# A change to a kernel

A Trainium2 kernel in raw Bass. Each change is traced through the code before it is run; then its result is given, and at the end why.

## The inputs

From the reference program:

~~~python
D_MODEL = 1024
BATCH = 1
SEQ = 512
DEPTH = 1
CHUNK = 64
QBLOCK = 128
A_HEADS = 8
A_HEAD_DIM = 64
A_WIDTH = A_HEADS * A_HEAD_DIM
KV_RANK = 128
IDX_HEADS = 8
IDX_DIM = 64
IDX_TOPK_MAX = 256
IDX_W_SCALE = (IDX_HEADS ** -0.5) * (IDX_DIM ** -0.5)
ATTN_SCALE = A_HEAD_DIM ** -0.5
NUM_BUCKETS = 32
MAX_DISTANCE = 128
B_HEADS = 4
B_KEY_DIM = 128
B_VAL_DIM = 128
B_WIDTH = B_HEADS * B_VAL_DIM
B_FDIM = B_HEADS * B_KEY_DIM
COL_AQ = A_WIDTH
COL_CKV = KV_RANK
COL_IQ = IDX_HEADS * IDX_DIM
COL_IK = IDX_DIM
COL_IW = IDX_HEADS
COL_HQ = B_FDIM
COL_HF = B_FDIM
COL_HI = B_WIDTH
COL_HG = B_WIDTH
IN_WIDTH = COL_AQ + COL_CKV + COL_IQ + COL_IK + COL_IW + COL_HQ + COL_HF + COL_HI + COL_HG
N_EXPERTS = 64
TOP_K = 8
N_GROUPS = 8
TOPK_GROUPS = 4
EXPERT_DIM = 256
SHARED_DIM = 256
ROUTED_SCALE = 2.5
MOE_BLOCK = 512
DEEPNORM_ALPHA = (2 * DEPTH) ** 0.25
DEEPNORM_BETA = (8 * DEPTH) ** -0.25
kernel_name = "hybrid_dsa_hgrn2_moe_deepnorm_adaln"
def setup_inputs(seed: int = 0) -> dict:
    key = jax.random.key(seed)
    ks = jax.random.split(key, 26)
    L, D = DEPTH, D_MODEL
    nrm = jax.random.normal
    f32 = jnp.float32
    return {
        "x": nrm(ks[0], (BATCH, SEQ, D), f32),
        "c": nrm(ks[1], (BATCH, D), f32),
        "w_ada": nrm(ks[2], (L, D, 6 * D), f32) * (0.1 * D ** -0.5),
        "b_ada": nrm(ks[3], (L, 6 * D), f32) * 0.02,
        "w_in": nrm(ks[4], (L, D, IN_WIDTH), f32) * D ** -0.5,
        "kv_norm_g": 1.0 + 0.02 * nrm(ks[5], (L, KV_RANK), f32),
        "w_uk": nrm(ks[6], (L, A_HEADS, A_HEAD_DIM, KV_RANK), f32) * KV_RANK ** -0.5,
        "w_uv": nrm(ks[7], (L, A_HEADS, KV_RANK, A_HEAD_DIM), f32) * (DEEPNORM_BETA * KV_RANK ** -0.5),
        "rel_bias": nrm(ks[8], (NUM_BUCKETS, A_HEADS), f32) * 0.5,
        "hgrn_lb": nrm(ks[9], (L, B_FDIM), f32),
        "gnorm_g": 1.0 + 0.02 * nrm(ks[10], (L, B_VAL_DIM), f32),
        "w_out": nrm(ks[11], (L, D, D), f32) * (DEEPNORM_BETA * D ** -0.5),
        "ln1_g": 1.0 + 0.02 * nrm(ks[12], (L, D), f32),
        "ln1_b": 0.02 * nrm(ks[13], (L, D), f32),
        "w_router": nrm(ks[14], (L, D, N_EXPERTS), f32) * D ** -0.5,
        "router_bias": 0.01 * nrm(ks[15], (L, N_EXPERTS), f32),
        "w_gate": nrm(ks[16], (L, N_EXPERTS, D, EXPERT_DIM), f32) * D ** -0.5,
        "w_up": nrm(ks[17], (L, N_EXPERTS, D, EXPERT_DIM), f32) * D ** -0.5,
        "w_down": nrm(ks[18], (L, N_EXPERTS, EXPERT_DIM, D), f32) * (DEEPNORM_BETA * EXPERT_DIM ** -0.5),
        "ws_gate": nrm(ks[19], (L, D, SHARED_DIM), f32) * D ** -0.5,
        "ws_up": nrm(ks[20], (L, D, SHARED_DIM), f32) * D ** -0.5,
        "ws_down": nrm(ks[21], (L, SHARED_DIM, D), f32) * (DEEPNORM_BETA * SHARED_DIM ** -0.5),
        "ln2_g": 1.0 + 0.02 * nrm(ks[22], (L, D), f32),
        "ln2_b": 0.02 * nrm(ks[23], (L, D), f32),
    }
def setup_inputs(seed=0):
    import zlib
    import numpy as np
    out = dict(_drawn_inputs(seed))
    spreads = {}
    factors = {'kv_norm_g': 5.013, 'gnorm_g': 2.901, 'ln2_g': 2.823, 'ln2_b': 2.909}
    for name, (base, spread) in spreads.items():
        noise = np.random.default_rng([zlib.crc32(name.encode()), seed]).standard_normal(out[name].shape)
        drawn = base * np.exp(spread * noise) if base else spread * noise
        out[name] = __import__('jax').numpy.asarray(drawn.astype(out[name].dtype))
    for name, factor in factors.items():
        out[name] = (out[name] * factor).astype(out[name].dtype)
    return out
~~~

## The kernel

This version passes the check below. Parts that the changes do not touch are left out, as marked.

~~~python
from contextlib import ExitStack
import concourse.bass as bass
import numpy as np
from concourse import mybir
F32 = mybir.dt.float32
BF16 = mybir.dt.bfloat16
F32R = mybir.dt.float32r
I32 = mybir.dt.int32
ALU = mybir.AluOpType
ACT = mybir.ActivationFunctionType
AX_X = mybir.AxisListType.X
P = 128
T, D = 512, 1024
NT = T // P
KD = D // P
# ... lines 16 to 18 left out
NE, ED, NG, TG, EK = 64, 256, 8, 4, 8
KF = ED // P
# ... lines 21 to 25 left out
FILL = -3.0e38
TAKEN = -3.4e38
RING = 4
W = 512
NBIAS = 640
# ... lines 31 to 36 stand in the diff
    out = [(s // (2 * m) == t // (2 * m)) & (s % (2 * m) < m) & (t % (2 * m) >= m) for m in LEVELS]
    return np.stack(out + [s == t], 1).astype(np.uint8).reshape(P, -1)
def bucket_onehot():
    starts = [8, 12, 16, 23, 32, 46, 64, 91]
    out = np.zeros((32, NBIAS), np.float32)
# ... lines 42 to 51 left out
def build(nc, x, c, w_ada, b_ada, w_in, kv_norm_g, w_uk, w_uv, rel_bias, hgrn_lb, gnorm_g, w_out,
          ln1_g, ln1_b, w_router, router_bias, w_gate, w_up, w_down, ws_gate, ws_up, ws_down,
          ln2_g, ln2_b, out):
# ... lines 55 to 65 left out
    u2_d = nc.dram_tensor("u2_rows", (T, D), F32).ap()
    y_d = nc.dram_tensor("expert_rows", (T * EK + P, D), F32).ap()
    with ExitStack() as ctx:
        def sb(name, shape, dt=F32, at=ctx):
            return at.enter_context(nc.sbuf_tensor(name, shape, dt))
        def sem(name):
            return ctx.enter_context(nc.semaphore(name))
        ps = [ctx.enter_context(nc.psum_tensor(f"ps{i}", [P, 512], F32)) for i in range(8)]
# ... lines 74 to 78 left out
        trib = sb("trib", [P, P], BF16)
        slot_row = sb("slot_row", [P, P])
        tok = sb("tok", [P, NT, 2], BF16)
        fk = sb("fk", [P, 2, HB * T])
        with ExitStack() as over:
# ... lines 84 to 89 stand in the diff
        stat = sb("stat", [P, 64])
        kT, qT = fk[:, 0, :], fk[:, 1, :]
        x1 = fk[:].rearrange("p a (b d) -> p (a b) d", d=D)
        mods = vg[:].rearrange("p t a n -> p (t a n)").rearrange("p (m d) -> p m d", d=D)
        lnrow = aqT[:].rearrange("p a t -> p (a t)").rearrange("p (m d) -> p m d", d=D)
        trunk = ctx.enter_context(ExitStack())
# ... lines 96 to 99 left out
        big1 = sb("big1", [P, 4, 1024], at=trunk)
# ... lines 101 to 121 left out
        vg4, fk4, ring1, ring2, ring3 = [a.rearrange("p j n -> p (j n)").rearrange("p (j n) -> p j n", n=D)
# ... lines 123 to 134 left out
        state = ya
        q_lat = uT
        biasT = big2[:].rearrange("p a (b n) -> p (a b) n", n=512)
        PT = big1[:].rearrange("p a (h n) -> p a h n", n=P)
        yaT = iqT
# ... lines 140 to 153 stand in the diff
        sel1 = sb("sel1", [P, 2, NT, P], BF16)
        gates = sb("gates", [P, NT, NE])
        akey = sb("akey", [P, NT, NE])
        posr = sb("posr", [P, NT, MAXPASS * NE + 8])
        idx = sb("idx", [P, 4], I32)
# ... lines 159 to 162 left out
        rt = sb("rt", [P, 6, NT * NE])
        grp = sb("grp", [P, NT * 8 * 12])
        maskb = sb("maskb", [P, NT, NE], BF16)
        nit = sb("nit", [1, 2], I32)
        SHARED = 1
        u2T = wx[:].rearrange("p u a n -> p (u a n)")[:, RING * KD * W:(RING + 1) * KD * W].rearrange("p (b n) -> p b n", n=T)
# ... lines 169 to 237 left out
        ln_loaded = sem("ln_loaded")
# ... lines 239 to 241 left out
        x1_ready = sem("x1_ready")
# ... lines 243 to 245 left out
        v_seq = sem("v_seq")
        a_seq = sem("a_seq")
        p_seq = sem("p_seq")
        class Steps:
            def __init__(self, eng, own):
                self.eng, self.own, self.n = eng, own, 0
# ... lines 252 to 254 left out
            def wait(self):
                self.eng.wait_ge(self.own, self.n)
        units = [("ada", [(0, 0, 4)]), ("ada", [(0, 4, 8)]), ("ada", [(D, 0, 4)]), ("ada", [(D, 4, 6), (D, 6, 8)])]
# ... lines 258 to 262 left out
        for n, (kind, parts) in enumerate(units):
            filled[n % RING] += 16 * (1 if kind == "ada" else len(parts))
            full_at.append(filled[n % RING])
# ... lines 266 to 270 left out
        def unit_full(eng, n):
            eng.wait_ge(ring_full[n % RING], full_at[n])
        def unit_free(eng, n):
            if units[n][0] == "ada":
                eng.wait_ge(ada_used, used_before[n][0])
            else:
                eng.wait_ge(z_done, used_before[n][1])
# ... lines 278 to 283 left out
        def normalise(dve, step, r, dst, t):
# ... lines 285 to 295 left out
            step(dve.tensor_scalar(r, r, stat[:, 16:17], stat[:, 34:35], ALU.subtract, ALU.mult))
            step.wait()
        NB = UNROLL * 6
# ... lines 299 to 306 left out
        route_ready = sem("route_ready")
        tri8_ready = sem("tri8_ready")
        gu_done = sem("gu_done")
        silu_ready = sem("silu_ready")
        h_ready = sem("h_ready")
# ... lines 312 to 316 left out
        y2_done = sem("y2_done")
# ... lines 318 to 325 left out
        idx_ready = sem("idx_ready")
        xg_zero = sem("xg_zero")
        gathered = [sem(f"gathered{i}") for i in range(2)]
        xt2_done = sem("xt2_done")
# ... lines 330 to 335 stand in the diff
        yg_summed = sem("yg_summed")
        diag_ready = sem("diag_ready")
        tile_taken = sem("tile_taken")
        scale_ready = sem("scale_ready")
# ... lines 340 to 342 left out
        out_stored = sem("out_stored")
        tri8 = sb("tri8", [P, 64])
        cnt = sb("cnt", [P, MAXPASS, NE])
        base = sb("base", [P, MAXPASS, NE])
# ... lines 347 to 353 stand in the diff
        wu_v = w_up[0].rearrange("e (p j) n -> e p (j n)", j=KD)
        wd_v = w_down[0].rearrange("e (p j) n -> e p (j n)", j=KF)
        VIRT = NT
        def slot_weights(s):
# ... lines 358 to 363 stand in the diff
        def steps(eng):
            eng.wait_ge(route_ready, 1)
            return eng.value_load(nit[0:1, 0:1], min_val=NE, max_val=MAXPASS * NE)
        def sync_tail(sp):
            sp.wait_ge(rows_used, ROWS)
            for dst, src in zip(flat_weights(SHARED), (ws_gate[0], ws_up[0], ws_down[0])):
                j = KD if src.shape[0] == D else KF
                sp.dma_start(dst, src.rearrange("(p j) n -> p (j n)", j=j)).then_inc(shared_loaded, 16)
            def load(s, e, parts=range(3)):
# ... lines 373 to 388 stand in the diff
            for b_ in range(2):
                sp.wait_ge(gathered[b_], 16)
            load(1, 1, (0, 1))
            load(2, 2, (2,))
            load(3, 3, (0,))
            sp.wait_ge(y2_done, VIRT)
            load(1, 1, (2,))
            n_steps = steps(sp)
# ... lines 397 to 401 left out
            def first_row(col):
                return sp.value_load(base_i[0:1, bass.ds(col, 1)], min_val=0, max_val=T * EK)
            n16 = sp.snap(n_steps * 16)
            with sp.Fori(0, n_steps - UNROLL, UNROLL) as i:
                i16 = sp.snap(i * 16)
                for u in range(UNROLL):
                    done = sp.snap(i + (VIRT + u + 1))
                    stored = sp.snap(i16 + (u + 4) * 16)
                    row = first_row(i + u)
                    e = sp.snap((i + (UNROLL + u)) % NE)
                    sp.wait_ge(gu_done, done)
                    load(u, e, (0, 1))
                    sp.wait_ge(y2_done, done)
                    load(u, e, (2,))
                    store(u, row, done, stored)
            for u in range(UNROLL):
                done = sp.snap(n_steps + (VIRT + u + 1 - UNROLL))
                row = first_row(n_steps + (u - UNROLL))
# ... lines 420 to 425 stand in the diff
                else:
                    sp.wait_ge(last_out, 1)
                sp.dma_start(out_t[:, t, :], x1[:, t, :]).then_inc(out_stored, 16)
            sp.wait_ge(out_stored, 16 * NT)
        def pool_tail(pool):
# ... lines 431 to 438 left out
            pool.memset(posr[:, :, MAXPASS * NE:], -1.0e6).then_inc(xg_zero, 1)
# ... lines 440 to 451 left out
            n_steps = steps(pool)
            last, zero = pool.alloc_register("last_row"), pool.alloc_register("row_zero")
            pool.reg_mov(zero, 0)
            def expert(i, u):
                pool.wait_ge(idx_ready, i + (u + 3))
                pool.reg_add(last, zero, T - 1)
                gather((u + 2) % 4, u % 2, last)
            for u in range(UNROLL):
                expert(0, u)
                pool.wait_ge(y2_left, VIRT)
                pool.wait_ge(y2_right, VIRT)
# ... lines 463 to 466 left out
            with pool.Fori(UNROLL, n_steps, UNROLL) as i:
                for u in range(UNROLL):
                    expert(i, u)
            pool.wait_ge(y_stored, 16 * n_steps + 64)
# ... lines 471 to 477 stand in the diff
                    t, k = (m - NB) // EK, (m - NB) % EK
                    if k < ON_DVE:
                        pool.wait_ge(yg_added, t + 1)
                    else:
                        pool.wait_ge(yg_summed, ON_PE * t + (k - ON_DVE) // 2 * 2 + 2)
                pool.indirect_dma_start(out=yg[:, m % NB, :], out_offset=None, in_=y_d[0:T * EK, :],
                                        in_offset=bass.IndirectOffsetOnAxis(ap=slot8i[:, m:m + 1], axis=0),
                                        bounds_check=last, oob_is_err=False).then_inc(yg_loaded[m % NB // 2], 16)
# ... lines 486 to 491 stand in the diff
                act.wait_ge(gu_done, n + 1)
                if not isinstance(n, int) or n >= 2:
                    act.wait_ge(ht_done, n - 1)
                act.activation(hs[:, u % 2, :], ps[u % 2][:, 0:ED], ACT.Silu).then_inc(silu_ready, 1)
            def turned(n, u):
                act.wait_ge(ht_done, n + 1)
                if not isinstance(n, int) or n >= 2:
                    act.wait_ge(y2_done, n - 1)
                act.activation(hT_hi[:, u % 2, :, :], ps[4][:, 0:ED].rearrange("p (j n) -> p j n", n=P),
                               ACT.Copy).then_inc(ht_ready, 1)
            def shared_out(t):
                act.wait_ge(y2_done, t + 1)
                act.wait_ge(u2_stored[0], 32)
                act.wait_ge(u2_stored[1], 32)
                act.activation(acc[:, t, 0:512], ps[6][:], ACT.Copy).then_inc(y2_left, 1)
                act.activation(acc[:, t, 512:1024], ps[7][:], ACT.Copy).then_inc(y2_right, 1)
            silu_gate(0, 0)
            silu_gate(1, 1)
            turned(0, 0)
# ... lines 511 to 540 stand in the diff
                        act.wait_ge(yg_summed, d - DIAGS + 1)
                    g = t * EK + ON_DVE + d % ON_PE
                    act.activation(diag[:, d % DIAGS, :], ident[:], ACT.Copy, scale=gate8[:, g:g + 1]).then_inc(diag_ready, 1)
            act.wait_ge(gu_done, n_steps + VIRT)
            act.wait_ge(xt2_dve, n_steps + 1)
            act.wait_ge(xt2_act, n_steps + 1)
# ... lines 547 to 558 left out
        def pe_tail(pe, turn_u2, router):
            def gate_up(n, u, s, lhs):
                if not isinstance(n, int) or n >= 2:
                    pe.wait_ge(h_ready, n - 1)
                for k, w in enumerate(slot_weights(s)[0:2]):
# ... lines 564 to 569 stand in the diff
                if not isinstance(n, int) or n >= 1:
                    pe.wait_ge(ht_lo_ready, n)
                for j in range(KF):
                    mm = pe.transpose(ps[4][:, j * P:(j + 1) * P], hs[:, u % 2, j::KF], ident[:])
                mm.then_inc(ht_done, 1)
            def down(n, u, s, weights):
                pe.wait_ge(ht_lo_ready, n + 1)
                pe.wait_ge(wd_ready, weights)
                if not isinstance(n, int) or n >= 1:
                    pe.wait_ge(y2_left, n)
                    pe.wait_ge(y2_right, n)
                hi, lo = (w[:].rearrange("p (j n) -> p j n", j=KF) for w in (wd_hi, wd_lo[s]))
                passes = [(a, w, j) for j in range(KF) for a, w in ((hT_hi, hi), (hT_hi, lo), (hT_lo, hi))]
                for half in range(2):
                    for k, (a, w, j) in enumerate(passes):
                        mm = pe.matmul(ps[6 + half][:], a[:, u % 2, j, :], w[:, j, half * 512:half * 512 + 512],
                                       start=(k == 0), stop=(k == len(passes) - 1))
                mm.then_inc(y2_done, 1)
            def places():
                pe.wait_ge(mask_ready, 1)
                for t in range(NT):
                    for q in range(t):
                        pe.matmul(ps[2][:, t * NE:(t + 1) * NE], onesb[:], maskb[:, q, :], start=(q == 0), stop=False)
                    pe.matmul(ps[2][:, t * NE:(t + 1) * NE], trib[:], maskb[:, t, :], start=(t == 0), stop=True)
                for t in range(NT):
                    mm = pe.matmul(ps[3][:, 0:NE], onesb[:], maskb[:, t, :], start=(t == 0), stop=(t == NT - 1))
                mm.then_inc(pos_done, 1)
            def tokens_of(n, k):
                pe.wait_ge(hot_ready, n + 1)
                if not isinstance(n, int) or n >= 1:
# ... lines 600 to 603 left out
            def turn_rows(buf):
# ... lines 605 to 607 left out
                mm.then_inc(xt2_done, 1)
            def shared_gate_up(t, first=0, last=2 * KD):
                if first == 0 and t >= 2:
                    pe.wait_ge(h_ready, t - 1)
                for m in range(first, last):
                    k, j = m // KD, m % KD
                    mm = pe.matmul(ps[t % 2][:, k * ED:(k + 1) * ED], u2T[:, j, t * P:(t + 1) * P],
                                   slot_weights(SHARED)[k][:, j, :], start=(j == 0), stop=(j == KD - 1))
                if last == 2 * KD:
                    mm.then_inc(gu_done, 1)
# ... lines 618 to 634 left out
            down(2, 2, SHARED, 1)
            pe.wait_ge(gathered[0], 16)
            turn_rows(0)
            turn_h(3, 3)
            down(3, 3, SHARED, 1)
# ... lines 640 to 649 stand in the diff
                    down(i + (VIRT + u - 1), u - 1, (u - 1) % UNROLL, i + (u + 1))
                turn_h(i + (VIRT + u), u)
            for u in range(UNROLL):
                expert(0, u)
            with pe.Fori(UNROLL, n_steps, UNROLL) as i:
                for u in range(UNROLL):
                    expert(i, u)
            down(n_steps + (VIRT - 1), UNROLL - 1, UNROLL - 1, n_steps + 1)
            pe.wait_ge(xt2_act, n_steps + 1)
            pe.wait_ge(xt2_dve, n_steps + 1)
            for t in range(NT):
                if t >= 2:
                    pe.wait_ge(tile_taken, t - 1)
                for k in range(ON_DVE, EK):
# ... lines 664 to 666 left out
                    for half in range(2):
                        mm = pe.matmul(ps[2 * (t % 2) + half][:], diag[:, d % DIAGS, :],
                                       yg[:, m % NB, half * 512:half * 512 + 512], start=(k == ON_DVE), stop=(k == EK - 1))
                    mm.then_inc(yg_summed, 1)
        def dve_tail(dve, step):
# ... lines 672 to 675 left out
                step.wait()
            def gate_times_up(n, u):
                dve.wait_ge(silu_ready, n + 1)
                dve.tensor_tensor(hs[:, u % 2, :], hs[:, u % 2, :], ps[u % 2][:, ED:2 * ED], ALU.mult).then_inc(h_ready, 1)
            def weights_low(s, n):
# ... lines 681 to 686 stand in the diff
                                  hT_hi[:, u % 2, :, :].bitcast(F32), ALU.subtract).then_inc(ht_lo_ready, 1)
            weights_low(SHARED, 1)
            dve.wait_ge(rout_exp, 1)
            dve.wait_ge(tri8_ready, 2)
            seq(dve.tensor_scalar(sc, sc, 1.0, None, ALU.add))
            seq(dve.reciprocal(sc, sc))
            seq(dve.tensor_tensor(sel.rearrange("p (t e) -> p t e", e=NE), sc.rearrange("p (t e) -> p t e", e=NE),
                                  rbias[:].unsqueeze(1).broadcast_to([P, NT, NE]), ALU.add))
            for g in range(G):
                step(dve.max(grp[:, 8 * g:8 * g + 8], sel[:, 8 * g:8 * g + 8]))
            step.wait()
            seq(dve.tensor_tensor(gs[:, 0:G], grp[:, 0:8 * G:8], grp[:, 1:8 * G:8], ALU.add))
            gate_times_up(0, 0)
            g4 = gs[:, 0:G].rearrange("p (t g) -> p t g", g=NG)
            other = g4.unsqueeze(2).broadcast_to([P, NT, NG, NG])
            this = g4.unsqueeze(3).broadcast_to([P, NT, NG, NG])
# ... lines 703 to 705 left out
            seq(dve.tensor_tensor(tmp2.rearrange("p (t n) -> p t n", n=NG * NG), tmp2.rearrange("p (t n) -> p t n", n=NG * NG),
                                  tri8[:].unsqueeze(1).broadcast_to([P, NT, NG * NG]), ALU.mult))
            seq(dve.tensor_tensor(tmp, tmp, tmp2, ALU.add))
            seq(dve.tensor_reduce(gs[:, G:2 * G], tmp.rearrange("p (g h) -> p g h", h=NG), AX_X, ALU.add))
            seq(dve.tensor_scalar(gs[:, 2 * G:3 * G], gs[:, G:2 * G], float(TG), None, ALU.is_lt))
            seq(dve.tensor_scalar(gs[:, 3 * G:4 * G], gs[:, 2 * G:3 * G], -1.0, -FILL, ALU.add, ALU.mult))
            grouped = lambda a: a.rearrange("p (g e) -> p g e", e=8)
            seq(dve.tensor_tensor(grouped(sel), grouped(sel), gs[:, 2 * G:3 * G].unsqueeze(2).broadcast_to([P, G, 8]), ALU.mult))
            seq(dve.tensor_tensor(grouped(sel), grouped(sel), gs[:, 3 * G:4 * G].unsqueeze(2).broadcast_to([P, G, 8]), ALU.add))
            for t in range(NT):
                step(dve.max(grp[:, 8 * t:8 * t + 8], sel[:, t * NE:(t + 1) * NE]))
            step.wait()
            for t in range(NT):
                step(dve.match_replace(sel[:, t * NE:(t + 1) * NE], grp[:, 8 * t:8 * t + 8], sel[:, t * NE:(t + 1) * NE], TAKEN))
# ... lines 720 to 722 left out
            turned_low(0, 0)
# ... lines 724 to 726 left out
            e_rows = lambda a: a.unsqueeze(1).broadcast_to([P, NT, NE])
            by_e = lambda a: a.rearrange("p (t e) -> p t e", e=NE)
            SHIFT = 1.0e6
            def shifted_places():
                dve.wait_ge(pos_done, 1)
                dve.wait_ge(xg_zero, 3)
                seq(dve.scalar_tensor_tensor(out=tmp2, in0=m_, scalar=SHIFT, in1=ps[2][:, 0:NT * NE], op0=ALU.mult, op1=ALU.add))
                seq(dve.tensor_scalar(posr[:, :, 0:NE], by_e(tmp2), -SHIFT, None, ALU.add))
            def counts():
                for r in range(MAXPASS):
                    step(dve.tensor_scalar(cnt[:, r, :], ps[3][:, 0:NE], float(-P * r), 0.0, ALU.add, ALU.max))
                seq(dve.tensor_reduce(grp[0:1, 40:41], ps[3][0:1, 0:NE], AX_X, ALU.max))
            def passes():
                for r in range(1, MAXPASS):
                    step(dve.tensor_scalar(posr[:, :, r * NE:(r + 1) * NE], by_e(tmp2), -SHIFT - P * r, None, ALU.add))
                seq(dve.tensor_scalar(cnt[:], cnt[:], float(P), None, ALU.min))
                seq(dve.tensor_copy(grow[:], ones[:, 0:1].broadcast_to([P, MAXPASS * NE])))
                seq(dve.tensor_tensor_scan(flat(base), grow[:], flat(cnt), 0.0, ALU.mult, ALU.add))
                seq(dve.tensor_tensor(flat(base), flat(base), flat(cnt), ALU.subtract))
                seq(dve.tensor_copy(base_i[:], base[0:1].rearrange("p r e -> p (r e)")))
                seq(dve.tensor_scalar(grp[0:1, 41:42], grp[0:1, 40:41], float(P), None, ALU.is_gt))
                for k in (2, 3):
                    seq(dve.tensor_scalar(grp[0:1, 42:43], grp[0:1, 40:41], float(k * P), None, ALU.is_gt))
                    seq(dve.tensor_tensor(grp[0:1, 41:42], grp[0:1, 41:42], grp[0:1, 42:43], ALU.add))
                dve.tensor_scalar(nit[0:1, 0:1], grp[0:1, 41:42], float(NE), float(NE), ALU.mult, ALU.add).then_inc(route_ready, 1)
            def gate_values():
                seq(dve.tensor_tensor(gf, sc, m_, ALU.mult))
                seq(dve.tensor_reduce(grp[:, 32:36], gates[:], AX_X, ALU.add))
                seq(dve.reciprocal(grp[:, 36:40], grp[:, 32:36]))
                seq(dve.scalar_tensor_tensor(out=gates[:], in0=gates[:], scalar=ROUTED_SCALE,
                                             in1=grp[:, 36:40].unsqueeze(2).broadcast_to([P, NT, NE]), op0=ALU.mult, op1=ALU.mult))
            def slot_keys():
                seq(dve.scalar_tensor_tensor(out=by_e(tmp), in0=by_e(tmp2), scalar=1.0 - SHIFT, in1=e_rows(base[:, 0, :]),
                                             op0=ALU.add, op1=ALU.add))
                for r in range(1, MAXPASS):
                    seq(dve.tensor_tensor(cnt[:, 0, :], base[:, r, :], base[:, r - 1, :], ALU.subtract))
                    seq(dve.tensor_scalar(cnt[:, 0, :], cnt[:, 0, :], float(-P), None, ALU.add))
# ... lines 764 to 767 left out
            def output_slots(tiles):
                for t in tiles:
                    seq(dve.max(slot8[:, t, :], akey[:, t, :]))
                    seq(dve.tensor_scalar(slot8i[:, t * EK:(t + 1) * EK], slot8[:, t, :], -1.0, None, ALU.add))
                    hit = rt[:, 4:6, :].rearrange("p a n -> p (a n)").rearrange("p (k e) -> p k e", e=NE)
                    seq(dve.tensor_tensor(hit, akey[:, t, :].unsqueeze(1).broadcast_to([P, EK, NE]),
                                          slot8[:, t, :].unsqueeze(2).broadcast_to([P, EK, NE]), ALU.is_equal))
                    seq(dve.tensor_tensor(hit, hit, gates[:, t, :].unsqueeze(1).broadcast_to([P, EK, NE]), ALU.mult))
                    seq(dve.tensor_reduce(gate8[:, t * EK:(t + 1) * EK], hit, AX_X, ALU.add))
            def one_hots(n, col, k):
                if not isinstance(n, int) or n >= 2:
                    dve.wait_ge(idx_done, n - 1)
                dve.tensor_tensor(sel1[:, k % 2, :, :], slot_row[:].unsqueeze(1).broadcast_to([P, NT, P]),
                                  col.broadcast_to([P, NT, P]), ALU.is_equal).then_inc(hot_ready, 1)
            def indices(n, k):
                dve.wait_ge(idx_done, n + 1)
                dve.tensor_scalar(low[:, k % 2:k % 2 + 1], ps[5][:, 1:2], float(OOB), None, ALU.add).then_inc(low_ready, 1)
# ... lines 785 to 788 left out
            one_hots(1, posr[:, :, 1:2], 1)
            counts()
            indices(0, 0)
            turned_low(1, 1)
            indices(1, 1)
# ... lines 794 to 805 stand in the diff
                dve.wait_ge(y2_done, i + (VIRT + u + 1))
# ... lines 807 to 830 stand in the diff
                dve.wait_ge(r_std, NT + t + 1)
                seq(dve.reciprocal(st[:, 14:15], st[:, 15:16]))
                dve.scalar_tensor_tensor(out=st[:, 13:14], in0=st[:, 12:13], scalar=-1.0, in1=st[:, 14:15],
                                         op0=ALU.mult, op1=ALU.mult).then_inc(scale_ready, 1)
            dve.wait_ge(sum_ready, NT)
            dve.wait_ge(ln_loaded, 64)
            for t in range(NT):
# ... lines 838 to 859 left out
                if t >= 1:
                    dve.wait_ge(normed, t)
                    seq(dve.tensor_tensor(acc[:, t - 1, :], acc[:, t - 1, :], lnrow[:, 0, :], ALU.mult))
                    dve.tensor_tensor(x1[:, t - 1, :], acc[:, t - 1, :], lnrow[:, 1, :], ALU.add).then_inc(row_out, 1)
# ... lines 864 to 866 left out
            seq(dve.tensor_tensor(r, r, lnrow[:, 0, :], ALU.mult))
            dve.tensor_tensor(x1[:, NT - 1, :], r, lnrow[:, 1, :], ALU.add).then_inc(last_out, 1)
        block = ctx.enter_context(nc.Block())
        @block.sync
        def _(sp):
            def load_unit(n):
# ... lines 873 to 875 left out
                if kind == "ada":
                    slot = ring[:, n % RING, :, :].rearrange("p j n -> p (j n)").rearrange("p (j n) -> p j n", n=D)
                    for k, (col, j0, j1) in enumerate(parts):
                        sp.dma_start(slot[:, j0 % 4:j0 % 4 + j1 - j0, :], ada_v[:, j0:j1, col:col + D])\
# ... lines 880 to 884 left out
            def load_rows(k):
                sp.dma_start(row_buf[k], ada_v[:, 4 * (k % 2):4 * (k % 2) + 4, (2 + k // 2) * D:(3 + k // 2) * D])\
# ... lines 887 to 912 left out
            sp.dma_start(vbias_d, vb.unsqueeze(1).broadcast_to([HA, P, NBIAS])).then_inc(vb_stored, 16)
# ... lines 914 to 948 left out
        def _(act):
# ... lines 950 to 957 left out
            small_load(bcol[:], b_ada[0, 0:2 * D].rearrange("(m p j) -> p m j", m=2, j=KD))
            act.wait_ge(ring_full[1], 16)
            small_load(kvg[:], kv_norm_g[0:1, :].broadcast_to([P, R]))
            small_load(gng[:], gnorm_g[0:1, :].broadcast_to([P, DK]))
# ... lines 962 to 965 left out
            small_load(rbias[:], router_bias[0:1, :].broadcast_to([P, NE]))
# ... lines 967 to 974 left out
            def evac(dst, func=ACT.Identity, src=None, scale=1.0):
                n = zc[0]
                act.wait_ge(z_done, n + 1)
                act.activation(dst, ps[n % 4][:] if src is None else src(ps[n % 4]), func, scale=scale).then_inc(z_evac, 1)
# ... lines 979 to 982 left out
            for t in range(NT):
                act.wait_ge(z_done, zc[0] + 1)
                act.activation(iw[:, t, :], ps[zc[0] % 4][:, 0:8], ACT.Copy, scale=IDX_SCALE)
# ... lines 986 to 996 left out
            act.activation(vb[:, 0:512], ps[5][0:HA, :], ACT.Copy)
            act.activation(vb[:, 512:NBIAS], ps[6][0:HA, 0:128], ACT.Copy).then_inc(vb_ready, 1)
# ... lines 999 to 1024 left out
            for n, dst in enumerate(rest):
# ... lines 1026 to 1031 left out
                if n == 2:
                    act.wait_ge(ct_done, 1)
                    act.activation(cT[:], ps[4][:], ACT.Copy).then_inc(ct_ready, 1)
# ... lines 1035 to 1037 left out
            for c_ in range(NT - 1):
                act.wait_ge(ket_done, c_ + 1)
                act.activation(ke_tok[:, c_, :], ps[c_][:], ACT.Copy).then_inc(ket_ready, 1)
# ... lines 1041 to 1047 left out
            def latent_query(i):
# ... lines 1049 to 1052 left out
                act.activation(q_lat[:, h, :], ps[2 + i % 2][:], ACT.Copy, scale=ATTN_SCALE).then_inc(ql_ready, 1)
            def features(c_):
# ... lines 1055 to 1057 left out
                act.activation(ybT[:, :, c_ * P:(c_ + 1) * P], ps[c_ % 2][:].rearrange("p (h n) -> p h n", n=P),
                               ACT.Copy).then_inc(ybt_ready, 1)
# ... lines 1060 to 1073 left out
            for m in range(3):
                act.dma_start(mods[:, m, :], mods_d[2 * m:2 * m + 2, :].rearrange("u n -> (u n)").unsqueeze(0).broadcast_to([P, D]))\
                    .then_inc(mods_loaded, 16)
            act.dma_start(mods[:, 3, :], b_ada[0:1, 5 * D:6 * D].broadcast_to([P, D])).then_inc(mods_loaded, 16)
# ... lines 1078 to 1080 left out
            act.dma_start(lnrow[:, 0, :], ln1_g[0:1, :].broadcast_to([P, D])).then_inc(ln_loaded, 16)
            act.dma_start(lnrow[:, 1, :], ln1_b[0:1, :].broadcast_to([P, D])).then_inc(ln_loaded, 16)
            for s in range(NSTEP):
# ... lines 1084 to 1093 left out
                if 0 <= s - 1 < NT * HA:
# ... lines 1095 to 1099 left out
                    act.activation(PT[:, 0:b + 1, h, :],
                                   ps[2 + n % 2][:, 0:P * (b + 1)].rearrange("p (k n) -> p k n", n=P),
                                   ACT.Copy).then_inc(pt_ready, 1)
                if s >= 2 and (s - 2) % 4 == 3 and s - 2 < NT * HA:
# ... lines 1104 to 1107 left out
                    act.activation(oT[:, g % 2, :], ps[4 + g % 2][:], ACT.Copy).then_inc(ot_ready, 1)
                if s >= 4 and (s - 4) % 8 == 7 and s - 4 < NT * HA:
                    b = (s - 4) // 8
                    act.wait_ge(yat_done, b + 1)
                    act.activation(yaT[:, :, b * P:(b + 1) * P], ps[7][:].rearrange("p (k n) -> p k n", n=P),
                                   ACT.Copy).then_inc(yat_ready, 1)
            for t in range(NT + 1):
# ... lines 1115 to 1117 left out
                if t >= 1:
                    for k in range(2):
                        act.wait_ge(u2t_done, 2 * t + k - 1)
                        act.activation(u2T[:, 4 * k:4 * k + 4, (t - 1) * P:t * P],
                                       ps[4 + k][:].rearrange("p (j n) -> p j n", n=P), ACT.Copy).then_inc(u2t_ready, 1)
            act.wait_ge(shared_loaded, 48)
            act.wait_ge(u2_ready, NT)
            act.activation(wd_hi[:], flat_weights(SHARED)[2], ACT.Copy).then_inc(wd_hi_ready, 1)
            act_tail(act)
        @block.tensor
        def _(pe):
# ... lines 1129 to 1152 left out
            def feature_tile(unit, col):
                bank = z_bank()
                for j in range(KD):
                    if unit == Z0 and col == 0:
                        pe.wait_ge(ut_ready, j + 1)
                    mm = pe.matmul(bank[:], ring[:, unit % RING, j, col:col + P], uT[:, j, :],
                                   start=(j == 0), stop=(j == KD - 1))
                mm.then_inc(z_done, 1)
            def token_tile(unit, t, col, w):
                bank = z_bank()
                for j in range(KD):
                    mm = pe.matmul(bank[:, 0:w], uT[:, j, t * P:(t + 1) * P], ring[:, unit % RING, j, col:col + w],
# ... lines 1165 to 1351 left out
            def router(t):
# ... lines 1353 to 1355 left out
                for j in range(KD):
                    mm = pe.matmul(ps[6][:, t * NE:(t + 1) * NE], u2T[:, j, t * P:(t + 1) * P], wr[:, j, :],
# ... lines 1358 to 1377 left out
        def _(dve):
            step = Steps(dve, v_seq)
            def ada_terms(w, j0, dst, used, late=False):
                for j in range(j0, j0 + 4):
# ... lines 1382 to 1387 left out
                    if j == j0 + 3:
                        ins.then_inc(used, 1)
# ... lines 1390 to 1417 left out
            for n in range(4):
# ... lines 1419 to 1421 left out
                ada_terms(ring[:, n, :, :].rearrange("p j n -> p (j n)").rearrange("p (j n) -> p j n", n=D), 4 * (n % 2),
# ... lines 1423 to 1476 left out
            dve.scalar_tensor_tensor(out=ke, in0=kT, scalar=0.0, in1=qe, op0=ALU.min,
                                     op1=ALU.subtract).then_inc(lf_dve, 1)
# ... lines 1479 to 1487 left out
            def merge(L):
                li = len(LEVELS) if L == 0 else L - 1
                for h in range(HB):
                    dve.wait_ge(att_done, 4 * L + h + 1)
                    dve.copy_predicated(at_[:, h * 512:(h + 1) * 512].rearrange("p (c n) -> p c n", n=P),
                                        lmask[:, li, :].unsqueeze(1).broadcast_to([P, NT, P]),
                                        ps[4 + h][:].rearrange("p (c n) -> p c n", n=P)).then_inc(att_used, 1)
            for l, m in enumerate(LEVELS):
# ... lines 1496 to 1498 left out
                dve.tensor_tensor(dec.rearrange("p (n w) -> p n w", w=2 * m), bv,
                                  bv[:, :, m - 1:m].broadcast_to([P, HB * T // (2 * m), 2 * m]),
                                  ALU.subtract).then_inc(dif_ready, 1)
# ... lines 1502 to 1519 left out
            dve.tensor_tensor(dec.rearrange("p (n w) -> p n w", w=P), bv, bv[:, :, P - 1:P].broadcast_to([P, 16, P]),
                              ALU.subtract).then_inc(dif_ready, 1)
# ... lines 1522 to 1524 left out
            for t in range(NT):
                v = vg[:, t, 1, :].rearrange("p (h n) -> p h n", n=DK)
                step(dve.tensor_tensor(v, v, gng[:].unsqueeze(1).broadcast_to([P, HB, DK]), ALU.mult))
# ... lines 1528 to 1542 left out
            for c_ in range(NT):
# ... lines 1544 to 1554 left out
                step(dve.tensor_tensor(adaacc[:, 0, :].rearrange("p (h n) -> p h n", n=DK),
                                       ps[4 + c_ % 2][:].rearrange("p (h n) -> p h n", n=DK),
                                       small[:, 28:32].unsqueeze(2).broadcast_to([P, HB, DK]), ALU.mult))
# ... lines 1558 to 1563 left out
            for s in range(NSTEP):
# ... lines 1565 to 1574 left out
                if s >= 3 and (s - 3) % 8 == 7 and s - 3 < NT * HA:
# ... lines 1576 to 1582 left out
                    dve.tensor_tensor(ya[:].rearrange("p (h e) -> p h e", e=DA),
                                      ps[6][:].rearrange("p (h e) -> p h e", e=DA),
                                      small[:, 96 + 8 * b:104 + 8 * b].unsqueeze(2).broadcast_to([P, HA, DA]),
# ... lines 1586 to 1588 left out
            dve.wait_ge(ln_loaded, 32)
            step(dve.tensor_tensor(r1[:, 0, :], lnrow[:, 1, :], mods[:, 2, :], ALU.mult))
            step.wait()
            step(dve.tensor_tensor(mods[:, 1, :], mods[:, 1, :], r1[:, 0, :], ALU.add))
            step(dve.tensor_tensor(mods[:, 2, :], mods[:, 2, :], lnrow[:, 0, :], ALU.mult))
            step.wait()
            for t in range(NT):
# ... lines 1596 to 1617 left out
                step(dve.tensor_tensor(r, r, lnrow[:, 0, :], ALU.mult))
                step.wait()
                dve.tensor_tensor(x1[:, t, :], r, lnrow[:, 1, :], ALU.add).then_inc(x1_ready, 1)
                dve.wait_ge(x1_ready, t + 1)
            dve_tail(dve, step)
def kernel(**inputs):
# ... lines 1624 to 1627 left out
    names = ["x", "c", "w_ada", "b_ada", "w_in", "kv_norm_g", "w_uk", "w_uv", "rel_bias", "hgrn_lb", "gnorm_g", "w_out",
             "ln1_g", "ln1_b", "w_router", "router_bias", "w_gate", "w_up", "w_down", "ws_gate", "ws_up", "ws_down",
             "ln2_g", "ln2_b"]
    arrays, args = {}, []
    for name in names:
        a = _np.ascontiguousarray(inputs[name])
        arrays[f"in_{name}"] = a
        args.append(nc.dram_tensor(f"in_{name}", a.shape, mybir.dt.from_np(a.dtype), kind="ExternalInput").ap())
    out = nc.dram_tensor("out_0", (1, T, D), F32, kind="ExternalOutput").ap()
# ... lines 1637 to 1640 left out
~~~

## The check

Each version is built for the chip and then run in the instruction-level simulator with its race detector on. The run must end, and the outputs must be finite and agree with the reference within bounds. A version can fail by a data race, a semaphore race, a deadlock, NaN or inf, wrong values, a read of memory that it has not written, or a refusal by the build. The simulator fills memory that was never written with NaN and refuses most reads of bytes that still belong to an earlier tile.

## Change 1, to the kernel above

~~~diff
--- before.py
+++ after.py
@@ -31,6 +31,7 @@
 LEVELS = [64, 32, 16, 8, 4, 2, 1]
 MAXPASS = NT
 UNROLL = 4
+J3 = 4
 OOB = 4096
 def level_masks():
     s, t = np.arange(P)[:, None], np.arange(P)[None, :]
@@ -84,6 +85,8 @@
             wd_hi = sb("wd_hi", [P, KF * D], F32R, at=over)
             hT_lo = sb("hT_lo", [P, 2, KF, P], F32R, at=over)
         vg = sb("vg", [P, NT, 2, 512])
+        with ExitStack() as over:
+            gu_hi = sb("gu_hi", [P, 2, J3, ED], F32R, at=over)
         aqT = sb("aqT", [P, 4, T])
         rbias = sb("rbias", [P, NE])
         wr = sb("wr", [P, KD, NE])
@@ -140,14 +143,18 @@
         r1, u2 = big1[:, 0:2, :], big1[:, 2:4, :]
         trunk.close()
         with ExitStack() as over:
-            wd_lo = []
+            gu_lo, wd_lo = [], []
             for s in range(UNROLL):
-                sb(f"over_gate_up{s}", [P, 4 * D], at=over)
+                gu_lo.append(sb(f"gu_lo{s}", [P, 2, KD, ED], F32R, at=over))
                 wd_lo.append(sb(f"wd_lo{s}", [P, KF * D], F32R, at=over))
         wx = sb("wx", [P, UNROLL, 6, D])
         acc = sb("acc", [P, NT, D])
         xg = sb("xg", [P, 2, D])
-        xT = sb("xT", [P, 2, KD, P])
+        with ExitStack() as over:
+            xT_hi = sb("xT_hi", [P, J3, P], F32R, at=over)
+            xT_lo = sb("xT_lo", [P, J3, P], F32R, at=over)
+        xT = sb("xT", [P, 2 * J3 + KD - J3, P])
+        xT_raw = xT[:, 2 * J3:, :]
         yb_ = sb("yrow", [P, 2, D])
         hs = sb("hs", [P, 2, ED])
         hT_hi = sb("hT_hi", [P, 2, KF, P], F32R)
@@ -330,6 +337,11 @@
         xt2_act = sem("xt2_act")
         xt2_dve = sem("xt2_dve")
         w_full = [sem(f"w_full{i}") for i in range(UNROLL)]
+        gu_full = [sem(f"gu_full{i}") for i in range(UNROLL)]
+        hi_used = sem("hi_used")
+        xt_raw_ready = sem("xt_raw_ready")
+        gu_hi_ready = sem("gu_hi_ready")
+        gu_lo_ready = sem("gu_lo_ready")
         y_stored = sem("y_stored")
         yg_loaded = [sem(f"yg_loaded{i}") for i in range(NB // 2)]
         yg_added = sem("yg_added")
@@ -347,7 +359,7 @@
         grow = sb("grow", [P, MAXPASS * NE])
         base_i = sb("base_i", [1, MAXPASS * NE], I32)
         yg = wx[:].rearrange("p a b d -> p (a b) d")
-        diag = xT[:].rearrange("p a j n -> p (a j) n")
+        diag = xT
         def pair_loaded(eng, m):
             eng.wait_ge(yg_loaded[m % NB // 2], 32 * (m // NB + 1))
         wg_v = w_gate[0].rearrange("e (p j) n -> e p (j n)", j=KD)
@@ -358,6 +370,8 @@
             w = wx[:, s, :, :].rearrange("p a n -> p (a n)")
             return (w[:, 0:2048].rearrange("p (j n) -> p j n", j=KD), w[:, 2048:4096].rearrange("p (j n) -> p j n", j=KD),
                     w[:, 4096:6144].rearrange("p (j n) -> p j n", j=KF))
+        def gate_up_weights(s):
+            return wx[:, s, 0:4, :].rearrange("p a n -> p (a n)").rearrange("p (k j n) -> p k j n", k=2, j=KD)
         def flat_weights(s):
             w = wx[:, s, :, :].rearrange("p a n -> p (a n)")
             return w[:, 0:2048], w[:, 2048:4096], w[:, 4096:6144]
@@ -373,16 +387,13 @@
                 for k in parts:
                     dst, src = flat_weights(s)[k], (wg_v, wu_v, wd_v)[k]
                     sp.dma_start(dst, src[e] if isinstance(e, int) else src[bass.ds(e, 1)].rearrange("o p n -> (o p) n"))\
-                        .then_inc(w_full[s], 16)
+                        .then_inc(w_full[s] if k == 2 else gu_full[s], 16)
             for t in range(NT):
                 if t == NT - 1:
                     sp.wait_ge(wo_done, NT)
                     load(0, 0)
                 sp.wait_ge(u2_ready, t + 1)
                 sp.dma_start(u2_d[t * P:(t + 1) * P, :], u2[:, t % 2, :]).then_inc(u2_stored[t % 2], 16)
-            sp.wait_ge(x1_ready, NT)
-            sp.dma_start(lnrow[:, 0, :], ln2_g[0:1, :].broadcast_to([P, D])).then_inc(ln_loaded, 16)
-            sp.dma_start(lnrow[:, 1, :], ln2_b[0:1, :].broadcast_to([P, D])).then_inc(ln_loaded, 16)
             load(2, 2, (0, 1))
             load(3, 3, (1, 2))
             sp.wait_ge(gu_done, VIRT)
@@ -420,6 +431,8 @@
                 stored = n16 + u * 16
                 done = sp.snap(sp.to_reg(done), min_val=1, max_val=1024)
                 store(u, row, done, stored)
+            sp.dma_start(lnrow[:, 0, :], ln2_g[0:1, :].broadcast_to([P, D])).then_inc(ln_loaded, 16)
+            sp.dma_start(lnrow[:, 1, :], ln2_b[0:1, :].broadcast_to([P, D])).then_inc(ln_loaded, 16)
             for t in range(NT):
                 if t < NT - 1:
                     sp.wait_ge(row_out, t + 1)
@@ -471,7 +484,8 @@
             for b_ in range(2):
                 pool.wait_ge(gathered[b_], 8 * n_steps + 16)
             for s in range(UNROLL):
-                pool.wait_ge(w_full[s], 12 * n_steps)
+                pool.wait_ge(w_full[s], 4 * n_steps)
+                pool.wait_ge(gu_full[s], 8 * n_steps)
             pool.reg_add(last, zero, T * EK - 1)
             for m in range(NT * EK):
                 if m >= NB:
@@ -486,6 +500,14 @@
         def act_tail(act):
             def weights_high(s):
                 act.activation(wd_hi[:], flat_weights(s)[2], ACT.Copy).then_inc(wd_hi_ready, 1)
+            def gate_up_high(s, loaded, used):
+                act.wait_ge(gu_full[s], loaded)
+                if used is not None:
+                    act.wait_ge(hi_used, used)
+                act.activation(gu_hi[:], gate_up_weights(s)[:, :, 0:J3, :], ACT.Copy).then_inc(gu_hi_ready, 1)
+            def rows_high(n):
+                act.wait_ge(xt2_done, n + 1)
+                act.activation(xT_hi[:], ps[2][:, 0:J3 * P].rearrange("p (j n) -> p j n", n=P), ACT.Copy).then_inc(xt2_act, 1)
             act.wait_ge(rout_done, 1)
             act.activation(rt[:, 0, :], ps[6][:, 0:NT * NE], ACT.Exp, scale=-1.0).then_inc(rout_exp, 1)
             def silu_gate(n, u):
@@ -511,30 +533,39 @@
             shared_out(0)
             turned(1, 1)
             shared_out(1)
+            act.wait_ge(x1_ready, NT)
+            gate_up_high(0, 32, None)
             silu_gate(2, 2)
             silu_gate(3, 3)
             turned(2, 2)
             shared_out(2)
-            act.wait_ge(xt2_done, 1)
-            act.activation(xT[:, 0, 0:4, :], ps[2][:].rearrange("p (j n) -> p j n", n=P), ACT.Copy).then_inc(xt2_act, 1)
+            rows_high(0)
             turned(3, 3)
             shared_out(3)
             n_steps = steps(act)
-            def expert(i, u):
+            def expert(i, u, more=True):
+                first = isinstance(i, int)
+                if not first or u >= 1:
+                    act.wait_ge(y2_done, i + (VIRT + u - 1))
+                    act.wait_ge(w_full[(u - 1) % UNROLL], 4 * i + (16 if u >= 1 else 0))
+                    weights_high((u - 1) % UNROLL)
+                    turned(i + (VIRT + u - 1), u - 1)
+                if more:
+                    gate_up_high((u + 1) % UNROLL, 8 * i + (32 if u < UNROLL - 1 else 64), i + (u + 1))
                 silu_gate(i + (VIRT + u), u)
-                act.wait_ge(xt2_done, i + (u + 2))
-                act.activation(xT[:, (u + 1) % 2, 0:4, :], ps[2][:].rearrange("p (j n) -> p j n", n=P),
-                               ACT.Copy).then_inc(xt2_act, 1)
-                act.wait_ge(y2_done, i + (VIRT + u))
-                act.wait_ge(w_full[u], 12 * i + 48)
-                weights_high(u)
-                turned(i + (VIRT + u), u)
+                rows_high(i + (u + 1))
             for u in range(UNROLL):
                 expert(0, u)
                 act.activation(x1[:, u, :], x1[:, u, :], ACT.Copy, scale=ALPHA).then_inc(x1_scaled, 1)
-            with act.Fori(UNROLL, n_steps, UNROLL) as i:
+            with act.Fori(UNROLL, n_steps - UNROLL, UNROLL) as i:
                 for u in range(UNROLL):
                     expert(i, u)
+            for u in range(UNROLL):
+                expert(n_steps - UNROLL, u, u < UNROLL - 1)
+            act.wait_ge(y2_done, n_steps + (VIRT - 1))
+            act.wait_ge(w_full[UNROLL - 1], 4 * n_steps)
+            weights_high(UNROLL - 1)
+            turned(n_steps + (VIRT - 1), UNROLL - 1)
             def diagonals(t):
                 for d in range(ON_PE * t, ON_PE * (t + 1)):
                     if d >= DIAGS:
@@ -564,6 +595,18 @@
                     for j in range(KD):
                         mm = pe.matmul(ps[u % 2][:, k * ED:(k + 1) * ED], lhs(j), w[:, j, :],
                                        start=(j == 0), stop=(j == KD - 1))
+                mm.then_inc(gu_done, 1)
+            def gate_up_split(n, u):
+                pe.wait_ge(h_ready, n - 1)
+                pe.wait_ge(gu_lo_ready, n - VIRT + 1)
+                raw = gate_up_weights(u)
+                bank = ps[u % 2][:].rearrange("p (k n) -> p k n", n=ED)
+                for j in range(J3):
+                    for k, (a, w) in enumerate(((xT_hi, gu_hi), (xT_hi, gu_lo[u]), (xT_lo, gu_hi))):
+                        mm = pe.matmul(bank, a[:, j, :], w[:, :, j, :], start=(j == 0 and k == 0), stop=False)
+                mm.then_inc(hi_used, 1)
+                for j in range(J3, KD):
+                    mm = pe.matmul(bank, xT_raw[:, j - J3, :], raw[:, :, j, :], start=False, stop=(j == KD - 1))
                 mm.then_inc(gu_done, 1)
             def turn_h(n, u):
                 pe.wait_ge(h_ready, n + 1)
@@ -640,10 +683,8 @@
             n_steps = steps(pe)
             def expert(i, u):
                 tokens_of(i + (u + 2), u)
-                pe.wait_ge(w_full[u], 12 * i + 48)
-                pe.wait_ge(xt2_act, i + (u + 1))
                 pe.wait_ge(xt2_dve, i + (u + 1))
-                gate_up(i + (VIRT + u), u, u, lambda j: xT[:, u % 2, j, :])
+                gate_up_split(i + (VIRT + u), u)
                 pe.wait_ge(gathered[(u + 1) % 2], 8 * i + 16 * ((u + 1) // 2 + 1))
                 turn_rows((u + 1) % 2)
                 if not isinstance(i, int) or u >= 1:
@@ -681,6 +722,17 @@
                 w = flat_weights(s)[2]
                 dve.wait_ge(wd_hi_ready, n)
                 dve.tensor_tensor(wd_lo[s][:], w, wd_hi[:].bitcast(F32), ALU.subtract).then_inc(wd_ready, 1)
+            def gate_up_low(s, n):
+                dve.wait_ge(gu_hi_ready, n + 1)
+                dve.tensor_tensor(gu_lo[s][:, :, 0:J3, :], gate_up_weights(s)[:, :, 0:J3, :], gu_hi[:].bitcast(F32),
+                                  ALU.subtract).then_inc(gu_lo_ready, 1)
+            def rows_low(n):
+                dve.wait_ge(xt2_done, n + 1)
+                dve.tensor_copy(xT_raw, ps[3][:, 0:(KD - J3) * P].rearrange("p (j n) -> p j n", n=P)).then_inc(xt_raw_ready, 1)
+                dve.wait_ge(xt_raw_ready, n + 1)
+                dve.wait_ge(xt2_act, n + 1)
+                dve.tensor_tensor(xT_lo[:], ps[2][:, 0:J3 * P].rearrange("p (j n) -> p j n", n=P), xT_hi[:].bitcast(F32),
+                                  ALU.subtract).then_inc(xt2_dve, 1)
             def turned_low(n, u):
                 dve.wait_ge(ht_ready, n + 1)
                 dve.tensor_tensor(hT_lo[:, u % 2, :, :], ps[4][:, 0:ED].rearrange("p (j n) -> p j n", n=P),
@@ -794,12 +846,12 @@
             one_hots(2, posr[:, :, 2:3], 0)
             gate_values()
             passes()
+            gate_up_low(0, 0)
             gate_times_up(2, 2)
             slot_keys()
             gate_times_up(3, 3)
             turned_low(2, 2)
-            dve.wait_ge(xt2_done, 1)
-            dve.tensor_copy(xT[:, 0, 4:8, :], ps[3][:].rearrange("p (j n) -> p j n", n=P)).then_inc(xt2_dve, 1)
+            rows_low(0)
             turned_low(3, 3)
             n_steps = steps(dve)
             def rows_out(i, u):
@@ -807,24 +859,29 @@
                 dve.wait_ge(y_stored, 16 * i + (16 * u + 48))
                 dve.tensor_tensor(yb_[:, u % 2, 0:512], ps[6][:], mods[:, 3, 0:512], ALU.mult).then_inc(y2_left, 1)
                 dve.tensor_tensor(yb_[:, u % 2, 512:1024], ps[7][:], mods[:, 3, 512:1024], ALU.mult).then_inc(y2_right, 1)
-            def expert(i, u):
+            def expert(i, u, more=True):
                 indices(i + (u + 2), u + 2)
                 col = slice(u + 3, u + 4) if isinstance(i, int) else bass.ds(i + (u + 3), 1)
                 one_hots(i + (u + 3), posr[:, :, col], u + 1)
+                if not isinstance(i, int) or u >= 1:
+                    weights_low((u - 1) % UNROLL, i + (u + 1))
+                    turned_low(i + (VIRT + u - 1), u - 1)
+                if more:
+                    gate_up_low((u + 1) % UNROLL, i + (u + 1))
                 gate_times_up(i + (VIRT + u), u)
-                dve.wait_ge(xt2_done, i + (u + 2))
-                dve.tensor_copy(xT[:, (u + 1) % 2, 4:8, :],
-                                ps[3][:].rearrange("p (j n) -> p j n", n=P)).then_inc(xt2_dve, 1)
+                rows_low(i + (u + 1))
                 if not isinstance(i, int) or u >= 1:
                     rows_out(i, u - 1)
-                weights_low(u, i + (u + 2))
-                turned_low(i + (VIRT + u), u)
             for u in range(UNROLL):
                 expert(0, u)
                 output_slots((u,))
-            with dve.Fori(UNROLL, n_steps, UNROLL) as i:
+            with dve.Fori(UNROLL, n_steps - UNROLL, UNROLL) as i:
                 for u in range(UNROLL):
                     expert(i, u)
+            for u in range(UNROLL):
+                expert(n_steps - UNROLL, u, u < UNROLL - 1)
+            weights_low(UNROLL - 1, n_steps + 1)
+            turned_low(n_steps + (VIRT - 1), UNROLL - 1)
             rows_out(n_steps, -1)
             def scales(t):
                 st = stat[:, 16 * t:16 * t + 16]
~~~

### Trace

1. Hunks in diff order:
 - `J3 = 4`.
 - `gu_hi` [P,2,4,256] F32R is placed in a closed stack before `aqT`. `gu_lo[s]` takes the place of `over_gate_up{s}`.
 - `xT` shrinks from 16 to 12 rows of P. `xT_hi`/`xT_lo` lie on rows 0-7, `xT_raw` on rows 8-11, and `diag = xT`.
 - New semaphores are `gu_full[4]`, `hi_used`, `xt_raw_ready`, `gu_hi_ready` and `gu_lo_ready`.
 - `load` splits its increments between `w_full` and `gu_full`. The ln2 loads and their `x1_ready` wait leave the head of `sync_tail`; the loads return after the stores.
 - pool waits on 4n and 8n, with n = `n_steps`.
 - act gets `gate_up_high` and `rows_high`, a reordered `expert` and a peeled last trip. PE gets `gate_up_split`. dve gets `gate_up_low`, `rows_low`, a reordered `expert` and the same peel.

2. Overlays. `lnrow` views `aqT` [P,4,512] as rows of 1024 and takes F32 DMAs, so it is 2048 words, 8192 bytes. `gu_hi` is 2*4*256*4 = 8192 bytes, exactly that range. `gu_lo[s]` is 4096 words and `wd_lo[s]` 2048, together one `wx` slot of 6144. Thus `gu_lo[s][:, :, 0:J3, :]` names the same bytes as `gate_up_weights(s)[:, :, 0:J3, :]`, and the subtraction is in place, element for element, on a two-source op that has no split 2-port mode.

3. Can `gu_hi` be written while ln1 is still being read? act runs `act.wait_ge(x1_ready, NT)` before `gate_up_high(0, 32, None)`, and the last `x1_ready` follows the last ln1 read. At the other end the ln2 DMAs follow `store(u, row, done, stored)`. The body of `store` is left out; its arguments carry `done` = n+VIRT for the last row. The last `gu_hi` reader on PE precedes the last `down`, and dve's read is behind `gu_lo_ready`. `ln_loaded` still totals 64.

4. What else did the removed `x1_ready` wait order? It stood before `load(2, 2, (0, 1))` and `load(3, 3, (1, 2))`, which write `wx` words 12288-16384 and 20480-24576. The first is the ring's last slot, and `wo_done` NT is already waited. The second depends on trunk lines left out. The risk is `r1`, which dve still reads for the last `x1` after `u2_ready`. In the passing code sp has no `u2_stored` wait before this load, so `u2` likely lies at 24576 or above and `r1` at 22528 or above. If four more KiB-words (iqT and the like) precede `big1`, it coincides with `acc`; that fits `shared_out` waiting on `u2_stored`. Printed lines do not show an overlap, so this remains an open risk.

5. `gu_full` counts. Each expert adds 32. For i=0, act waits 32 for slots 1, 2, 3 and 64 for slot 0. For i=4: 64, 64, 64, then 96. In the peel, i=n-4: slots 1-3 wait 8(n-4)+32 = 8n, and slot 0's last wait in the loop is 8(n-8)+64 = 8n. Each slot gets n/4 loads, 8n. `w_full`: u=1, i=0 waits 16 on slot 0; u=0, i=4 waits 16 on slot 3; the end waits 4n. All are full totals, and a slot's reload follows `gu_done` or `y2_done`, so no partial count can pass.

6. `gu_hi` handoff for expert m: act waits `hi_used` m, which is PE finished with m-1; dve waits `gu_hi_ready` m+1; PE waits `gu_lo_ready` n-VIRT+1 = m+1. dve's read of the old `gu_hi` precedes the `gu_lo_ready` that PE needed before `hi_used`. PE's raw rows j=4..7 arrive through `gu_full` → act → dve → PE, so the dropped `w_full` wait is covered. The reload after `gu_done` also follows dve's in-place write.

7. Row handoff. `turn_rows` for m+1 follows split m on PE, and matmuls complete in program order per the Trainium skill's TensorE page; thus `xt2_done` m+2 covers reads of `xT_hi`, `xT_lo` and `xT_raw`. dve reads ps[3] while act reads ps[2], different banks, then reads ps[2] after `xt2_act`. PE rewrites both banks only after `xt2_dve` m+1, which implies act's copy. No collision.

8. Does the new order deadlock? Expert m:
 - PE: tokens(m+2), split(m), rows(m+1), down(m-1), turn_h(m).
 - act: `weights_high(m-1)` needs down(m-2), `turned(m-1)` needs turn_h(m-1), both in PE's trip m-1; then high(m+1) after split(m), silu(m), `rows_high(m+1)`.
 - dve: indices, one-hots, low(m-1), `turned_low(m-1)`, gate_up_low(m+1), times_up(m), `rows_low(m+1)`, `rows_out(m-1)`.
 
 Split(m) needs gu_lo(m) and rows(m) from dve's trip m-1. Down(m-1) needs `wd_ready` m+1 and `turned_low(m-1)`, early in dve's trip m, and `y2_left` from `rows_out(m-2)`. sp loads slot (m+1)%4 in trip m-3, whose store needs only older rows. No cycle.

9. First trip: `gate_up_low(0, 0)` precedes dve's `gate_times_up(2, 2)`. act reaches the high copy after `shared_out(1)`, which needs down(1), fed by `turned_low(1, 1)`, already issued. `rows_low(0)` follows `turned_low(2, 2)`, which lets `shared_out(2)` and then `rows_high(0)` run. u=0 skips the low part, and `wd_hi_ready` then counts i+u+1 for expert u-1, matching `down`'s weights count i+(u+1).

10. Last trip: the peel runs m=n-4..n-1 with `more` false only for u=3, giving n high copies and n low ones, against n PE waits. The trailing `weights_low(UNROLL - 1, n_steps + 1)` and `turned_low` serve the last `down`. `xt2_act` and `xt2_dve` reach n+1. The largest `posr` column is n+2 ≤ 258 < 264.

11. Operand legality: `bank` is [P,2,256], 512 fp32, one bank. `start` is set once, over the whole bank, and later products add. F32R operands are written as F32R by act or dve; raw operands are F32 on both sides. Two splits leave only the lo×lo product out, which is small. Reads of `gu_hi` as F32 use bitcast, as `wd_hi` does.

12. `diag` now has 12 rows where there were 16. `DIAGS` is in lines left out, so whether it is at most 12 cannot be seen. act writes `diag` after `gu_done` n+VIRT and `xt2_dve` n+1, so the old rows are finished. pool writes `yg` over `wx` after `gu_full` 8n and `y_stored` 16n+64.

13. Weighing: counts, orders and overlays all close on printed lines. The riskiest new access is act's write of `gu_hi` over `lnrow`, closed by `act.wait_ge(x1_ready, NT)`. What stays open are the early `load(3, 3, (1, 2))` against `r1` and the hidden `DIAGS`; neither is shown to fail. The forecast is that the version passes.

Verdict before the run: it passes the check (chance of passing: 77 in 100).

### Result

The version failed with a data race.

~~~text
RaceCondition: Single-core race (core 0)
WRITE(wx) without proper synchronization with prior op READ(big1) which is DVE instruction #441, but this WRITE is only synchronized with DVE instructions through #439. The current op is SDMA packets on HWDGE queue of SP (qSPDynamicHW) engines 0,1,2,3,4,5,6,7,8,9,10,11,12,13,14,15 (#40 on engine 0).
Prior Instruction I-4214 : DVE TensorTensor wait:S[v_seq]>=240 out=[dt.float32@fk_set+3072:[[4096, 128], [1, 1024]]] in=[dt.float32@big1_set+1024:[[4096, 128], [1, 1024]], dt.float32@aqT_set+1024:[[2048, 128], [1, 1024]]] op=AluOpType.add  update:S[x1_ready]++1
Current Instruction I-117 :  SP DMACopy out=[dt.float32@wx_set+22528:[[24576, 128], [1, 2048]]] in=[dt.float32@in_w_down_set+786432:[[2048, 128], [1, 2048]]] queue=qSPDynamicHW mode=Copy oob_is_err=True cce_op=AluOpType.bypass single_packet=False ant_dge_precooked=True  update:S[w_full3]+=16
~~~

## Why change 1 failed

Another version passed the same check. Against the failing version:

~~~diff
--- before.py
+++ after.py
@@ -377,7 +377,8 @@
             return w[:, 0:2048], w[:, 2048:4096], w[:, 4096:6144]
         def steps(eng):
             eng.wait_ge(route_ready, 1)
-            return eng.value_load(nit[0:1, 0:1], min_val=NE, max_val=MAXPASS * NE)
+            more = eng.value_load(nit[0:1, 0:1], min_val=0, max_val=(MAXPASS - 1) * NE)
+            return eng.snap(more + NE)
         def sync_tail(sp):
             sp.wait_ge(rows_used, ROWS)
             for dst, src in zip(flat_weights(SHARED), (ws_gate[0], ws_up[0], ws_down[0])):
@@ -394,6 +395,7 @@
                     load(0, 0)
                 sp.wait_ge(u2_ready, t + 1)
                 sp.dma_start(u2_d[t * P:(t + 1) * P, :], u2[:, t % 2, :]).then_inc(u2_stored[t % 2], 16)
+            sp.wait_ge(x1_ready, NT)
             load(2, 2, (0, 1))
             load(3, 3, (1, 2))
             sp.wait_ge(gu_done, VIRT)
@@ -560,8 +562,9 @@
             with act.Fori(UNROLL, n_steps - UNROLL, UNROLL) as i:
                 for u in range(UNROLL):
                     expert(i, u)
+            tail = act.snap(act.to_reg(n_steps - UNROLL), min_val=NE - UNROLL, max_val=MAXPASS * NE)
             for u in range(UNROLL):
-                expert(n_steps - UNROLL, u, u < UNROLL - 1)
+                expert(tail, u, u < UNROLL - 1)
             act.wait_ge(y2_done, n_steps + (VIRT - 1))
             act.wait_ge(w_full[UNROLL - 1], 4 * n_steps)
             weights_high(UNROLL - 1)
@@ -800,7 +803,7 @@
                 for k in (2, 3):
                     seq(dve.tensor_scalar(grp[0:1, 42:43], grp[0:1, 40:41], float(k * P), None, ALU.is_gt))
                     seq(dve.tensor_tensor(grp[0:1, 41:42], grp[0:1, 41:42], grp[0:1, 42:43], ALU.add))
-                dve.tensor_scalar(nit[0:1, 0:1], grp[0:1, 41:42], float(NE), float(NE), ALU.mult, ALU.add).then_inc(route_ready, 1)
+                dve.tensor_scalar(nit[0:1, 0:1], grp[0:1, 41:42], float(NE), None, ALU.mult).then_inc(route_ready, 1)
             def gate_values():
                 seq(dve.tensor_tensor(gf, sc, m_, ALU.mult))
                 seq(dve.tensor_reduce(grp[:, 32:36], gates[:], AX_X, ALU.add))
@@ -878,8 +881,9 @@
             with dve.Fori(UNROLL, n_steps - UNROLL, UNROLL) as i:
                 for u in range(UNROLL):
                     expert(i, u)
+            tail = dve.snap(dve.to_reg(n_steps - UNROLL), min_val=NE - UNROLL, max_val=MAXPASS * NE)
             for u in range(UNROLL):
-                expert(n_steps - UNROLL, u, u < UNROLL - 1)
+                expert(tail, u, u < UNROLL - 1)
             weights_low(UNROLL - 1, n_steps + 1)
             turned_low(n_steps + (VIRT - 1), UNROLL - 1)
             rows_out(n_steps, -1)
~~~

Change 1 moves the two ln2 loads behind the last expert stores in `sync_tail` and drops `sp.wait_ge(x1_ready, NT)` with them. That wait also stood in front of `load(2, 2, (0, 1))` and `load(3, 3, (1, 2))`.

`wx` is allocated after `trunk.close()`, so it reuses trunk space. Slot 3 starts at word 3*6144 = 18432, and its down part covers 22528 to 24576, the message's `wx_set+22528` with 2048 words. The prior op reads `big1_set+1024`, which is `r1[:, 1, :]`, and `aqT_set+1024`, which is `lnrow[:, 1, :]`. It increments `x1_ready`, and it writes `fk_set+3072`, which is `x1[:, 3, :]`, so it is the last `x1` add.

Without the wait, sp holds only what it waited on earlier, likely `u2_ready` NT. That covers DVE through #439; the add is #441. I-117 may therefore overwrite `r1` before the add has read it.

The deciding rule comes from the message: a write must be synchronised with the earlier read. The repair's `sp.wait_ge(x1_ready, NT)` before both loads restores this order and cures the race. Its other hunks change how `n_steps` is read and bounded; they put no wait before these loads. The same loads stood in the passing kernel, protected by that wait.

A chip could be harmed too: the Trainium skill's architecture page calls unsynchronised concurrent access a real hazard. Whether the DMA lands early enough there is not run.

The trace in hindsight. Step 4 reached the right place and let it go. It asked what the removed `x1_ready` wait ordered, gave the correct range 20480-24576 for `load(3, 3, (1, 2))`, and named `r1` as still being read for the last `x1`. It even placed `r1` "at 22528 or above", a range that includes the words 22528 to 24576 of the load's down part. It then assumed, with "If four more KiB-words", that the buffer coincides with `acc`, and ended at "Printed lines do not show an overlap".

The printed code shows `r1, u2 = big1[:, 0:2, :], big1[:, 2:4, :]`, then `trunk.close()`, then `wx`. It shows the add with `.then_inc(x1_ready, 1)`, and after the change no sp wait on `x1_ready` before the load. No remaining wait was quoted that orders the load after that add.

Step 13 listed this as open, yet forecast a pass and claimed that "counts, orders and overlays all close". It also called act's write of `gu_hi` over `lnrow` the riskiest new access, although that one is closed by a printed wait and the DMA of step 4 is not. The other count checked again, the `gu_full` totals in step 5, holds. The repair passed with `diag` and `DIAGS` unchanged, so that open question did not hide a fault that the check reports.

To carry over. When a wait is removed along with the transfer it seemed to serve, check every later DMA on that queue that writes reused space, and require a remaining wait that covers the old buffer's last reader.
